# A change to a kernel

A Trainium2 kernel in raw Bass. Each change is traced through the code before it is run; then its result is given, and at the end why.

## The inputs

From the reference program:

~~~python
D_MODEL = 1024
BATCH = 1
SEQ = 256
DEPTH = 2
HEAD_DIM = 64
N_HEADS_SB = 8
N_HEADS_RET = 8
N_HEADS_SWA = 16
N_KV_SWA = 4
WINDOW = 128
Q_BLOCK = 128
RET_CHUNK = 128
ROPE_THETA = 10000.0
N_GROUPS = 4
EXPERTS_PER_GROUP = 8
N_EXPERTS = N_GROUPS * EXPERTS_PER_GROUP
TOP_K_IN_GROUP = 2
D_EXPERT = 512
MOE_BLOCK = 256
EPS = 1e-6
W_SB = N_HEADS_SB * HEAD_DIM
W_RET = N_HEADS_RET * HEAD_DIM
IN_AB = 3 * W_SB + 4 * W_RET
OUT_AB = W_SB + W_RET
W_Q_SWA = N_HEADS_SWA * HEAD_DIM
W_KV_SWA = N_KV_SWA * HEAD_DIM
IN_C = W_Q_SWA + 2 * W_KV_SWA
N_EVEN = (DEPTH + 1) // 2
N_ODD = DEPTH // 2
kernel_name = 'hybrid_sb_retnet_swa_hmoe'
_drawn_inputs = setup_inputs
def setup_inputs(seed: int = 0) -> dict:
    key = jax.random.key(seed)
    ks = jax.random.split(key, 20)
    f32 = jnp.float32
    nrm = lambda k, shape, fan_in: jax.random.normal(k, shape, f32) * (fan_in ** -0.5)
    return {
        'x': jax.random.normal(ks[0], (BATCH, SEQ, D_MODEL), f32),
        'attn_norm_g': 1.0 + 0.02 * jax.random.normal(ks[1], (DEPTH, D_MODEL), f32),
        'ffn_norm_g': 1.0 + 0.02 * jax.random.normal(ks[2], (DEPTH, D_MODEL), f32),
        'w_in_ab': nrm(ks[3], (N_EVEN, D_MODEL, IN_AB), D_MODEL),
        'w_out_ab': nrm(ks[4], (N_EVEN, OUT_AB, D_MODEL), OUT_AB),
        'ret_gn_g': 1.0 + 0.02 * jax.random.normal(ks[5], (N_EVEN, W_RET), f32),
        'w_in_c': nrm(ks[6], (N_ODD, D_MODEL, IN_C), D_MODEL),
        'b_in_c': 0.02 * jax.random.normal(ks[7], (N_ODD, IN_C), f32),
        'sinks': 0.5 * jax.random.normal(ks[8], (N_ODD, N_HEADS_SWA), f32),
        'w_out_c': nrm(ks[9], (N_ODD, W_Q_SWA, D_MODEL), W_Q_SWA),
        'b_out_c': 0.02 * jax.random.normal(ks[10], (N_ODD, D_MODEL), f32),
        'w_group': nrm(ks[11], (DEPTH, D_MODEL, N_GROUPS), D_MODEL),
        'w_expert_router': nrm(ks[12], (DEPTH, D_MODEL, N_EXPERTS), D_MODEL),
        'w_gate': nrm(ks[13], (DEPTH, N_EXPERTS, D_MODEL, D_EXPERT), D_MODEL),
        'w_up': nrm(ks[14], (DEPTH, N_EXPERTS, D_MODEL, D_EXPERT), D_MODEL),
        'w_down': nrm(ks[15], (DEPTH, N_EXPERTS, D_EXPERT, D_MODEL), D_EXPERT),
        'final_norm_g': 1.0 + 0.02 * jax.random.normal(ks[16], (D_MODEL,), f32),
    }
def setup_inputs(seed=0):
    import zlib
    import numpy as np
    out = dict(_drawn_inputs(seed))
    spreads = {}
    factors = {'sinks': 4.896, 'final_norm_g': 2.864}
    for name, (base, spread) in spreads.items():
        noise = np.random.default_rng([zlib.crc32(name.encode()), seed]).standard_normal(out[name].shape)
        drawn = base * np.exp(spread * noise) if base else spread * noise
        out[name] = __import__('jax').numpy.asarray(drawn.astype(out[name].dtype))
    for name, factor in factors.items():
        out[name] = (out[name] * factor).astype(out[name].dtype)
    return out
~~~

## The kernel

This version passes the check below. Parts that the changes do not touch are left out, as marked.

~~~python
from contextlib import ExitStack
import numpy as np
import concourse.bass as bass
from concourse import mybir
F32 = mybir.dt.float32
I32 = mybir.dt.int32
ALU = mybir.AluOpType
ACT = mybir.ActivationFunctionType
AX_X = mybir.AxisListType.X
P = 128
D = 1024
S = 256
NB = S // P
KD = D // P
HD = 64
HALF = 512
DEPTH = 2
SB_HEADS = 8
SB_GROUPS = SB_HEADS // 2
RET_HEADS = 8
TRI = 384
AB_IN = 7
AB_UNITS = AB_IN + 2
SWA_HEADS = 16
KV_HEADS = 4
C_IN = 3
C_UNITS = C_IN + 2
EXPERTS = 32
# ... lines 29 to 32 left out
CAP = 64
# ... lines 34 to 43 left out
def tables(attn_norm_g, ffn_norm_g, ret_gn_g, w_group, w_expert_router):
    f32 = np.float32
    p, c = np.arange(P)[:, None], np.arange(P)[None, :]
    before = (p < c).astype(f32)
# ... lines 48 to 51 left out
    sin2 = np.concatenate([-sin, sin], 1).reshape(NB, P, HD).transpose(1, 0, 2).reshape(P, -1)
    gains = np.stack([attn_norm_g, ffn_norm_g], 1).reshape(2 * DEPTH, P, KD).transpose(1, 0, 2).reshape(P, -1)
    early = np.concatenate([gains, np.eye(P, dtype=f32), before, before - 1, cos2, sin2], 1)
# ... lines 55 to 60 stand in the diff
    router = np.concatenate([w_group, w_expert_router], 2).reshape(DEPTH, P, KD, ROUTER)
    router = router.transpose(1, 0, 2, 3).reshape(P, -1)
    gn_gain = ret_gn_g[0].reshape(4, P).T
    late = np.concatenate([router, gn_gain, swa, np.tile(row, (P, 1))], 1)
    return early.astype(f32), late.astype(f32), decay.reshape(P, -1).astype(f32)
def hybrid_trunk(nc, x, w_in_ab, w_out_ab, w_in_c, b_in_c, sinks, w_out_c, b_out_c, w_gate, w_up, w_down,
                 final_norm_g, early_table, late_table, decay_table, out):
    ctx = ExitStack()
    with ctx:
# ... lines 70 to 77 left out
        hnT = sb("hnT", [P, KD, S])
# ... lines 79 to 93 left out
        def carve(*shape, at=None):
            n = int(np.prod(shape))
            lo = pos[0] if at is None else at
            if at is None:
                pos[0] += n
            assert lo + n <= 16800
            v = arena[:, lo:lo + n]
            if len(shape) == 2:
                v = v.rearrange("p (a b) -> p a b", a=shape[0])
            if len(shape) == 3:
                v = v.rearrange("p (a b c) -> p a b c", a=shape[0], b=shape[1])
            return v
        sb_qT, sb_kT, sb_v = carve(SB_GROUPS, S), carve(SB_GROUPS, S), carve(NB, HALF)
        sb_w = carve(4, TRI)
        r_q, r_k, r_v, r_gate = (carve(NB, HALF) for _ in range(4))
# ... lines 109 to 127 stand in the diff
        xeT = carve(KD, P)
# ... lines 129 to 135 stand in the diff
            v = tmp[:, spent[0]:spent[0] + n]
            spent[0] += n
            if len(shape) == 2:
# ... lines 139 to 154 left out
        for table, parts in ((early, EARLY), (late, LATE)):
            lo = 0
# ... lines 157 to 160 left out
        ident, before, neg_from = spot["ident"], spot["before"], spot["neg_from"]
# ... lines 162 to 166 left out
        bank = [ctx.enter_context(nc.psum_tensor(f"bank{i}", [P, HALF], F32)) for i in range(8)]
# ... lines 168 to 176 left out
        normed = sem("normed")
        h_done = sem("h_done")
        out_ready = sem("out_ready")
# ... lines 180 to 191 stand in the diff
        for l in range(DEPTH):
            m = {n: sem(f"m{l}_{n}") for n in (
                "logits", "group_less", "group_exp", "second", "second_exp", "chosen", "ranked", "fullest",
# ... lines 195 to 200 left out
        w_ab_v = w_in_ab[0].rearrange("(p k) n -> p k n", k=KD)
        w_c_v = w_in_c[0].rearrange("(p k) n -> p k n", k=KD)
        wo_ab_v = w_out_ab[0].rearrange("(u c p) n -> u p c n", u=2, p=P)
# ... lines 204 to 209 stand in the diff
            return ring[:, s, :].rearrange("p (c n) -> p c n", c=4)
        def c_slot(u):
            return (AB_UNITS + u) % RING
        def moe_slot(l, j):
            return (AB_UNITS + l * C_UNITS + j) % RING
        def flat(v):
            return v.rearrange("p a b -> p (a b)")
# ... lines 217 to 230 left out
        def of_block(t, b):
            return t[:, b * P:(b + 1) * P]
# ... lines 233 to 237 left out
        def head_rows(t, head, chunk=None):
            off = (head % 2) * HD
            return t[off:off + HD, head // 2 if chunk is None else chunk, :]
# ... lines 241 to 294 left out
        def _(pool):
            steps = [0]
# ... lines 297 to 312 left out
                pool.tensor_tensor(flat(dst), flat(rope_a), flat(rope_b), ALU.add).then_inc(ab["roped"], 1)
# ... lines 314 to 332 left out
            for u in range(C_IN):
                heads = SB_HEADS if u else KV_HEADS
# ... lines 335 to 350 left out
        def _(act):
            steps = [0]
# ... lines 353 to 367 left out
            act.dma_start(flat(decay), decay_table).then_inc(decay_in, 16)
            def evac(u, dst, func, scale):
                act.wait_ge(ab["used"], u + 1)
                for j in range(2):
                    op = act.activation(dst[j], bank[2 * (u % 2) + j][:], func, scale=scale)
                op.then_inc(ab["act_evac"], 1)
            def chunks(t):
                return [flat(t[:, 2 * j:2 * j + 2, :]) for j in range(2)]
            def blocks(t):
                return [t[:, b, :] for b in range(NB)]
# ... lines 378 to 396 left out
            log1p(2)
            evac(5, blocks(r_v), ACT.Copy, 1.0)
# ... lines 399 to 409 stand in the diff
                act.activation(g_exp, g_less, ACT.Exp).then_inc(m["group_exp"], 1)
                act.wait_ge(m["second"], 1)
                act.activation(e_ratio, e_max2, ACT.Exp).then_inc(m["second_exp"], 1)
                def silu(i, first=False):
                    act.wait_ge(m["used"], 3 * i + 1)
                    if not first:
                        act.wait_ge(m["hidden"], i)
                    act.activation(e_silu, bank[6][:], ACT.Silu).then_inc(m["silu"], 1)
                def copy_hidden(i):
                    act.wait_ge(m["h_turned"], i + 1)
                    act.activation(flat(e_hT), bank[6][:], ACT.Copy).then_inc(m["hT"], 1)
                def copy_last(i):
                    act.wait_ge(m["used"], 3 * i)
                    act.activation(e_y[:, HALF:D], bank[5][:], ACT.Copy).then_inc(m["y_high"], 1)
                    act.wait_ge(m["pickT"], i)
                    act.activation(pick_wT, bank[7][:, 0:S], ACT.Copy).then_inc(m["pickT_sb"], 1)
# ... lines 426 to 435 left out
            act.dma_start(sinks_b[:], row_bcast(sinks, SWA_HEADS)).then_inc(bias_in, 16)
            act.dma_start(c_bin, row_bcast(b_in_c, C_IN * HALF)).then_inc(bias_in, 16)
            act.dma_start(c_bout, row_bcast(b_out_c, D)).then_inc(bias_in, 16)
            act.dma_start(final_gain, row_bcast(final_norm_g, D)).then_inc(bias_in, 16)
            experts(0)
            mean_squares(2)
            def turn_in(done, n, dst, banks, scale, signal):
                act.wait_ge(done, n)
                for j in range(2):
                    op = act.activation(flat(dst[:, 2 * j:2 * j + 2, :]), bank[banks[j]][:], ACT.Copy, scale=scale)
                op.then_inc(signal, 1)
            def prob(t):
                act.wait_ge(cc["masked"], t + 1)
                if t >= 2:
                    act.wait_ge(cc["p_turned"], t - 1)
# ... lines 451 to 453 left out
                op.then_inc(cc["prob"], 1)
                if t % 4 == 3:
                    act.wait_ge(cc["sink"], t // 4 + 1)
# ... lines 457 to 471 stand in the diff
        @block.tensor
        def _(pe):
            def turn(dst, src):
                return pe.transpose(dst, src, ident)
            def turn_normed(n):
                if n == 0:
                    pe.wait_ge(early_in, 16)
                for b in range(NB):
                    pe.wait_ge(rms_done, NB * n + b + 1)
                    for k in range(KD):
                        op = turn(of_block(bank[4 + 2 * b + k // 4], k % 4), hr[:, b, k, :])
# ... lines 483 to 493 stand in the diff
                s = u % RING
# ... lines 495 to 502 stand in the diff
                else:
                    for c in range(4):
                        for k in range(KD):
                            op = pe.matmul(dst[c // 2][:, (c % 2) * S:(c % 2 + 1) * S],
# ... lines 507 to 525 stand in the diff
                    pe.wait_ge(ones_set, 2)
                for s in range(2):
                    dst, t = bank[4 + 2 * (g % 2) + s], sb_w[:, 2 * (g % 2) + s, :]
                    for cols, src, m in (((0, S), (0, S), neg_from), ((P, S), (S, TRI), neg_ones[:]),
                                         ((S, TRI), (S, TRI), neg_from)):
                        op = pe.matmul(dst[:, cols[0]:cols[1]], m, t[:, src[0]:src[1]], start=False, stop=True,
                                       skip_group_check=True)
                op.then_inc(ab["cum"], 1)
            def stick_values(g):
# ... lines 535 to 549 stand in the diff
            in_proj(2)
            stick_scores(0)
            in_proj(3)
# ... lines 553 to 557 left out
            stick_scores(2)
            in_proj(5)
# ... lines 560 to 614 stand in the diff
                    op = turn(of_block(bank[2 + b], c), r_c[:, b, c * P:(c + 1) * P])
# ... lines 616 to 626 stand in the diff
                for b in range(NB):
                    for k in range(KD):
                        op = pe.matmul(bank[0][:, b * CAP:b * CAP + ROUTER], hnT[:, k, b * P:(b + 1) * P],
# ... lines 630 to 644 left out
                def both(i, kind, dst, lhsT, steps, cols):
                    for s in range(2):
                        pe.wait_ge(m["landed"][2 * kind + s], 16 * (i + 1))
                    unit = [(slot_out if kind == 2 else slot_in)(moe_slot(l, 2 * kind + s)) for s in range(2)]
                    for q in range(steps):
                        for s in range(2):
                            rows = slice(s * CAP, (s + 1) * CAP)
# ... lines 652 to 660 left out
                def combine(i, first=False, last=False):
# ... lines 662 to 664 left out
                    for b in range(NB):
                        for half in range(2):
                            op = pe.matmul(bank[2 * b + half][:], pick_wT[:, b * P:(b + 1) * P],
                                           e_y[:, half * HALF:(half + 1) * HALF], start=first, stop=last,
                                           skip_group_check=True)
                    if last:
                        op.then_inc(m["combined"], 1)
                def pair(i, first=False, second=False, final=False):
# ... lines 673 to 680 left out
                    both(i, 1, bank[7], xeT, KD, slice(0, DE)).then_inc(m["used"], 1)
# ... lines 682 to 696 left out
                    both(i, 2, bank[5], e_hT, MH, slice(HALF, D)).then_inc(m["used"], 1)
# ... lines 698 to 707 left out
                pair(last, final=True)
                turn_weights(n)
                combine(n, last=True)
# ... lines 711 to 727 stand in the diff
                    for b in range(NB):
                        lo = (c % 2) * S + b * P
# ... lines 730 to 795 stand in the diff
        def _(dve):
            steps = [0]
            def link(op):
                steps[0] += 1
                op.then_inc(dve_step, 1)
                dve.wait_ge(dve_step, steps[0])
            def norm(n):
                for b in range(NB):
                    dve.wait_ge(rooted, NB * n + b + 1)
                    if n < 2 * DEPTH:
                        dve.tensor_scalar(hr[:, b].rearrange("p k c -> p c k"),
                                          h[:, b, :].rearrange("p (c k) -> p c k", k=KD), rstd[:, n, b:b + 1], None,
                                          ALU.mult).then_inc(rms_done, 1)
                    else:
                        dve.scalar_tensor_tensor(out=flat(hr[:, b]), in0=h[:, b, :], scalar=rstd[:, n, b:b + 1],
                                                 in1=final_gain, op0=ALU.mult, op1=ALU.mult).then_inc(out_ready, 1)
            def spread_normed(n):
                dve.wait_ge(early_in, 16)
                for b in range(NB):
                    for q in range(2):
                        dve.wait_ge(turned, 4 * n + 2 * b + q + 1)
                        dve.tensor_tensor(hnT[:, 4 * q:4 * q + 4, b * P:(b + 1) * P],
                                          bank[4 + 2 * b + q][:].rearrange("p (k c) -> p k c", k=4),
                                          spread(gains[:, n, 4 * q:4 * q + 4], P), ALU.mult).then_inc(normed, 1)
# ... lines 820 to 834 left out
            def concat(g):
# ... lines 836 to 838 left out
                op.then_inc(ab["cat"], 1)
            def rotate(v):
                dve.wait_ge(ab["used"], 4 + v)
                if v:
                    dve.wait_ge(ab["roped"], v)
                for b in range(NB):
                    src = bank[2 * ((3 + v) % 2) + b][:]
# ... lines 846 to 848 left out
                op.then_inc(ab["rope_mul"], 1)
# ... lines 850 to 862 left out
            dve.wait_ge(ab["rq_turned"], 1)
            for j in range(2):
                op = dve.tensor_copy(flat(r_qT[:, 2 * j:2 * j + 2, :]), bank[2 + j][:])
            op.then_inc(ab["rq"], 1)
# ... lines 867 to 880 stand in the diff
            dve.tensor_reduce(gn_sum[:, 0], by_head[0], AX_X, ALU.add)
            link(dve.tensor_reduce(gn_sum[:, 1], by_head[1], AX_X, ALU.add))
# ... lines 883 to 891 left out
            dve.wait_ge(ab["act_evac"], 5)
            dve.tensor_tensor(flat(r_c), flat(r_c), flat(r_gate), ALU.mult).then_inc(ab["gn"], 1)
# ... lines 894 to 898 left out
            def residual(b, banks):
                for half in range(2):
                    cols = slice(half * HALF, (half + 1) * HALF)
                    op = dve.tensor_tensor(h[:, b, cols], h[:, b, cols], bank[banks[2 * b + half]][:], ALU.add)
                op.then_inc(h_done, 1)
            dve.wait_ge(ab["out"], 1)
            residual(0, OUT_BANKS)
            dve.wait_ge(ab["used"], AB_UNITS)
            residual(1, OUT_BANKS)
            def experts(l):
# ... lines 909 to 951 left out
                rows = rank.rearrange("p b g e -> p b (g e)")
# ... lines 953 to 955 left out
                for j in range(PASSES):
                    cols = slice(j * EXPERTS, (j + 1) * EXPERTS)
# ... lines 958 to 1011 left out
            experts(0)
            norm(2)
# ... lines 1014 to 1020 stand in the diff
                for b in range(NB):
                    op = dve.tensor_tensor(c_in[:, b, :], bank[2 * (u % 2) + b][:], c_bin[:, C_COLS[u]:C_COLS[u] + HALF],
                                           ALU.add)
                op.then_inc(cc["biased"], 1)
                dve.wait_ge(cc["biased"], u + 1)
                if u == 0:
                    dve.tensor_copy(c_v, c_in[:, :, w:2 * w])
                for b in range(NB):
# ... lines 1029 to 1034 stand in the diff
                else:
                    for copy in range(2):
                        for b in range(NB):
                            op = dve.tensor_tensor(
                                c_k[:, b].rearrange("p (h a c) -> p h a c", h=KV_HEADS, a=2)[:, :, copy, :],
# ... lines 1040 to 1045 stand in the diff
                    dve.wait_ge(cc["prob"], t - 1)
                for b, cols in enumerate((slice(0, P), slice(P, TRI))):
                    op = dve.tensor_tensor_reduce(out=c_s[:, t % 2, cols], in0=bank[4 + t % 2][:, cols],
                                                  in1=swa_mask[:, cols], scale=1.0, scalar=sink_neg[:, t:t + 1],
                                                  op0=ALU.add, op1=ALU.min, accum_out=c_min[:, t, b:b + 1])
                op.then_inc(cc["masked"], 1)
                if t % 4 == 3:
                    dve.wait_ge(cc["masked"], t + 1)
                    dve.tensor_tensor(c_den[:, t - 3:t + 1, :], c_min[:, t - 3:t + 1, :],
                                      spread(sink_neg[:, t - 3:t + 1], NB), ALU.subtract).then_inc(cc["sink"], 1)
            def copy_p(t):
                dve.wait_ge(cc["p_turned"], t + 1)
                if t >= 2:
                    dve.wait_ge(cc["o"], t - 1)
                dve.tensor_copy(c_pT[:, t % 2, :], bank[6 + t % 2][:, 0:TRI]).then_inc(cc["pT"], 1)
            def normalise(g):
                hs = slice(4 * g, 4 * g + 4)
                dve.wait_ge(cc["prob"], 4 * g + 4)
                dve.wait_ge(cc["sink_exp"], g + 1)
                link(dve.tensor_tensor(c_den[:, hs, :], c_den[:, hs, :], c_sum[:, hs, :], ALU.add))
                link(dve.reciprocal(c_den[:, hs, :], c_den[:, hs, :]))
                dve.wait_ge(cc["o"], 4 * g + 4)
                for b in range(NB):
                    op = dve.tensor_tensor(c_o[:, b, g * S:(g + 1) * S].rearrange("p (h e) -> p h e", e=HD),
# ... lines 1070 to 1092 stand in the diff
            norm(4)
_INS = ["x", "w_in_ab", "w_out_ab", "w_in_c", "b_in_c", "sinks", "w_out_c", "b_out_c", "w_gate", "w_up",
        "w_down", "final_norm_g"]
# ... lines 1096 to 1107 left out
~~~

## The check

Each version is built for the chip and then run in the instruction-level simulator with its race detector on. The run must end, and the outputs must be finite and agree with the reference within bounds. A version can fail by a data race, a semaphore race, a deadlock, NaN or inf, wrong values, a read of memory that it has not written, or a refusal by the build. The simulator fills memory that was never written with NaN and refuses most reads of bytes that still belong to an earlier tile.

## Change 1, to the kernel above

~~~diff
--- before.py
+++ after.py
@@ -55,6 +55,7 @@
     log_g = np.log(f32(1.0) - f32(2.0) ** (f32(-5.0) - np.arange(RET_HEADS, dtype=f32)))
     ahead = np.arange(S, dtype=f32)[None, None, :] - np.arange(P, dtype=f32)[:, None, None]
     decay = np.where(ahead >= 0, np.exp(log_g[None, :, None] * np.maximum(ahead, 0)), 0) * HD ** -0.5
+    decay = np.concatenate([decay, decay[:, :, 0:P]], 2)
     diag = np.where(c <= p, 0, BIG)
     swa = np.concatenate([diag, np.where(c > p, 0, BIG), diag], 1)
     row = np.concatenate([np.arange(CAP), np.arange(GROUPS, 0, -1), np.arange(PER_GROUP, 0, -1)])
@@ -109,19 +110,19 @@
         rope_a, rope_b = carve(NB, HALF), carve(NB, HALF)
         r_w = carve(2, TRI)
         catT = carve(KD, S)
-        decay = carve(RET_HEADS, S)
-        r_qT = hnT[:, 0:4, :]
-        r_kT = hnT[:, 4:8, :]
+        decay = carve(RET_HEADS, TRI)
+        r_qT, r_kT = sb_qT, sb_kT
         r_c, r_sq = rope_a, rope_b
+        r_oT = r_sq.rearrange("p b c -> p (b c)").rearrange("p (c n) -> p c n", c=4)
         pos[0] = 0
         c_q, c_k, c_v = carve(NB, D), carve(NB, KV_HEADS * 2 * HD), carve(NB, KV_HEADS * HD)
         c_in, c_a, c_b = carve(NB, HALF), carve(NB, HALF), carve(NB, HALF)
         c_kT = carve(KV_HEADS, S)
         c_s, c_p, c_pT = carve(2, TRI), carve(2, TRI), carve(2, TRI)
         c_o = carve(NB, D)
+        c_qT = [carve(4, S), hnT[:, 0:4, :]]
         c_min, c_sum, c_den = (carve(SWA_HEADS, NB) for _ in range(3))
         c_bin, c_bout = carve(C_IN * HALF), carve(D)
-        c_qT = hnT
         attT = carve(KD, S, at=0)
         pos[0] = 0
         pick, pick_w = carve(NB, P), carve(NB, P)
@@ -129,7 +130,7 @@
         e_silu, e_h, e_hT = carve(DE), carve(DE), carve(MH, P)
         e_y = carve(D)
         pick_wT = carve(S)
-        final_gain = carve(D, at=15700)
+        final_gain = carve(D, at=15776)
         spent = [0]
         def small(*shape):
             n = int(np.prod(shape))
@@ -180,12 +181,13 @@
         out_done = sem("out_done")
         ab = {n: sem("ab_" + n) for n in (
             "used", "act_evac", "rope_mul", "roped", "z", "log1p", "softplus", "cum", "expw",
-            "weights", "av", "cat", "rq_turned", "rk_turned", "rq", "rk", "inner", "decayed", "ret_o",
+            "weights", "av", "cat", "rq_turned", "rk_turned", "rq", "rk", "inner", "decayed", "ret_o", "oT", "ret_turned",
             "gn", "gn_var", "gn_root", "gn_turned", "gn_cat", "out")}
         ab_landed = [sem(f"ab_landed{i}") for i in range(RING)]
         cc = {n: sem("c_" + n) for n in (
             "used", "biased", "rope_swap", "roped", "k_turned", "k", "q_turned", "q", "scores", "masked",
-            "prob", "sink", "sink_exp", "p_turned", "pT", "o", "o_norm", "o_turned", "att_act", "att_dve",
+            "prob", "sink", "sink_exp", "p_turned", "pT", "o", "o_norm", "low_turned", "att_low", "high_turned",
+            "att_high_act", "att_high_dve",
             "out", "bias_h")}
         c_landed = [sem(f"c_landed{i}") for i in range(C_UNITS)]
         moe = []
@@ -204,6 +206,7 @@
         wo_c_v = w_out_c[0].rearrange("(u c p) n -> u p c n", u=2, p=P)
         C_COLS = [2 * HALF, 0, HALF]
         OUT_BANKS = [0, 1, 6, 7]
+        C_OUT_BANKS = [2, 3, 6, 7]
         def slot_in(s):
             return ring[:, s, :].rearrange("p (k n) -> p k n", k=KD)
         def slot_out(s):
@@ -399,11 +402,14 @@
             stick_weights(2)
             log1p(3)
             stick_weights(3)
-            evac(6, blocks(r_gate), ACT.Silu, 1.0)
             act.wait_ge(ab["rk_turned"], 1)
             for j in range(2):
-                op = act.activation(flat(r_kT[:, 2 * j:2 * j + 2, :]), bank[4 + j][:], ACT.Copy)
+                op = act.activation(flat(r_kT[:, 2 * j:2 * j + 2, :]), bank[2 + j][:], ACT.Copy)
             op.then_inc(ab["rk"], 1)
+            evac(6, blocks(r_gate), ACT.Silu, 1.0)
+            for j in range(2):
+                act.wait_ge(ab["ret_o"], 2 * j + 2)
+                act.activation(flat(r_oT[:, 2 * j:2 * j + 2, :]), bank[4 + j][:], ACT.Copy).then_inc(ab["oT"], 1)
             def experts(l):
                 m = moe[l]
                 act.wait_ge(m["group_less"], 1)
@@ -457,15 +463,21 @@
                     act.activation(c_den[:, t - 3:t + 1, :], c_den[:, t - 3:t + 1, :],
                                    ACT.Exp).then_inc(cc["sink_exp"], 1)
             turn_in(cc["k_turned"], 1, c_kT, (6, 7), 1.0, cc["k"])
-            turn_in(cc["q_turned"], 1, c_qT[:, 0:4, :], (4, 5), -(HD ** -0.5), cc["q"])
+            turn_in(cc["q_turned"], 1, c_qT[0], (4, 5), -(HD ** -0.5), cc["q"])
+            def low(b):
+                act.wait_ge(cc["low_turned"], b + 1)
+                act.activation(attT[:, 0:4, b * P:(b + 1) * P], bank[1][:].rearrange("p (c n) -> p c n", c=4),
+                               ACT.Copy).then_inc(cc["att_low"], 1)
             for t in range(SWA_HEADS):
-                if t == 6:
-                    turn_in(cc["q_turned"], 2, c_qT[:, 4:8, :], (2, 3), -(HD ** -0.5), cc["q"])
+                if t == 8:
+                    turn_in(cc["q_turned"], 2, c_qT[1], (2, 3), -(HD ** -0.5), cc["q"])
+                if t == 14:
+                    low(0)
                 prob(t)
-            for b in range(NB):
-                act.wait_ge(cc["o_turned"], 2 * b + 2)
-                act.activation(attT[:, 4:8, b * P:(b + 1) * P], bank[3 + 2 * b][:].rearrange("p (c n) -> p c n", c=4),
-                               ACT.Copy).then_inc(cc["att_act"], 1)
+            low(1)
+            act.wait_ge(cc["high_turned"], 1)
+            act.activation(attT[:, 4:8, 0:P], bank[4][:].rearrange("p (c n) -> p c n", c=4),
+                           ACT.Copy).then_inc(cc["att_high_act"], 1)
             mean_squares(3)
             experts(1)
             mean_squares(4)
@@ -483,11 +495,11 @@
                         if k % 4 == 3:
                             op.then_inc(turned, 1)
                 pe.wait_ge(normed, 4 * (n + 1))
-            def project(dst, unit):
-                for b in range(NB):
-                    for k in range(KD):
-                        op = pe.matmul(dst[b][:], hnT[:, k, b * P:(b + 1) * P], unit[:, k, :],
-                                       start=(k == 0), stop=(k == KD - 1))
+            def project(dst, unit, steps=range(NB * KD)):
+                for step in steps:
+                    b, k = divmod(step, KD)
+                    op = pe.matmul(dst[b][:], hnT[:, k, b * P:(b + 1) * P], unit[:, k, :],
+                                   start=(k == 0), stop=(k == KD - 1))
                 return op
             turn_normed(0)
             def in_proj(u):
@@ -495,8 +507,8 @@
                 pe.wait_ge(ab_landed[s], 16 * (u // RING + 1))
                 if u in (2, 3, 4):
                     pe.wait_ge(ab["act_evac"], u - 1)
-                if u in (5, 6):
-                    pe.wait_ge(ab["rope_mul"], u - 4)
+                if u == 5:
+                    pe.wait_ge(ab["rope_mul"], 1)
                 dst = bank[2 * (u % 2):2 * (u % 2) + 2]
                 if u >= 2:
                     op = project(dst, slot_in(s))
@@ -507,19 +519,19 @@
                                            slot_in(s)[:, k, c * P:(c + 1) * P], hnT[:, k, :],
                                            start=(k == 0), stop=(k == KD - 1))
                 op.then_inc(ab["used"], 1)
-            def triangle(dst, kT, qT):
-                pe.matmul(dst[:, 0:S], kT[:, 0:P], qT, start=True, stop=True, skip_group_check=True)
-                return pe.matmul(dst[:, S:TRI], kT[:, P:S], qT[:, P:S], start=False, stop=True,
-                                 skip_group_check=True)
+            def triangles(dst, kT, qT, pair):
+                heads = [(dst[s], head_rows(kT, 2 * pair + s), head_rows(qT, 2 * pair + s)) for s in range(2)]
+                for d, k, q in heads:
+                    pe.matmul(d[:, 0:S], k[:, 0:P], q, start=True, stop=True, skip_group_check=True)
+                for d, k, q in heads:
+                    op = pe.matmul(d[:, S:TRI], k[:, P:S], q[:, P:S], start=False, stop=True, skip_group_check=True)
+                return op
             def stick_scores(g):
                 if g == 0:
                     pe.wait_ge(ab["act_evac"], 2)
                 if g >= 2:
                     pe.wait_ge(ab["cat"], g - 1)
-                for s in range(2):
-                    head = 2 * g + s
-                    op = triangle(bank[4 + 2 * (g % 2) + s], head_rows(sb_kT, head), head_rows(sb_qT, head))
-                op.then_inc(ab["z"], 1)
+                triangles(bank[4 + 2 * (g % 2):6 + 2 * (g % 2)], sb_kT, sb_qT, g).then_inc(ab["z"], 1)
             def stick_sums(g):
                 pe.wait_ge(ab["softplus"], 2 * g + 2)
                 if g == 0:
@@ -535,15 +547,12 @@
                 pe.wait_ge(ab["weights"], 2 * g + 2)
                 if g == 0:
                     pe.wait_ge(ab["act_evac"], 3)
-                for s in range(2):
-                    head = 2 * g + s
-                    t = sb_w[:, 2 * (g % 2) + s, :]
-                    rows = slice(s * HD, (s + 1) * HD)
-                    v = [sb_v[:, b, head * HD:(head + 1) * HD] for b in range(NB)]
-                    lo, hi = (bank[4 + 2 * (g % 2) + b][rows, TRI:HALF] for b in range(NB))
-                    pe.matmul(lo, v[0], t[:, 0:P], start=True, stop=True)
-                    pe.matmul(hi, v[0], t[:, P:S], start=True, stop=False)
-                    op = pe.matmul(hi, v[1], t[:, S:TRI], start=False, stop=True)
+                for b, cols, to in ((0, slice(0, P), 0), (0, slice(P, S), 1), (1, slice(S, TRI), 1)):
+                    for s in range(2):
+                        head = 2 * g + s
+                        op = pe.matmul(bank[4 + 2 * (g % 2) + to][s * HD:(s + 1) * HD, TRI:HALF],
+                                       sb_v[:, b, head * HD:(head + 1) * HD], sb_w[:, 2 * (g % 2) + s, cols],
+                                       start=(b == 0), stop=(b == to))
                 op.then_inc(ab["av"], 1)
             in_proj(0)
             in_proj(1)
@@ -560,55 +569,64 @@
             stick_values(1)
             stick_sums(2)
             stick_scores(3)
-            in_proj(6)
+            def turn_r(src):
+                for c in range(4):
+                    for b in range(NB):
+                        lo = (c % 2) * S + b * P
+                        op = turn(bank[2 + c // 2][:, lo:lo + P], src[:, b, c * P:(c + 1) * P])
+                return op
+            pe.wait_ge(ab_landed[0], 32)
+            pe.wait_ge(ab["rope_mul"], 2)
+            project(bank[0:2], slot_in(0), range(0, 10))
+            pe.wait_ge(ab["act_evac"], 4)
+            pe.wait_ge(ab["roped"], 2)
+            turn_r(r_q).then_inc(ab["rq_turned"], 1)
             stick_values(2)
             stick_sums(3)
-            pe.wait_ge(ab["act_evac"], 4)
-            pe.wait_ge(ab["roped"], 2)
-            for c in range(4):
-                for b in range(NB):
-                    op = turn(bank[2 + c // 2][:, (c % 2) * S + b * P:(c % 2) * S + (b + 1) * P],
-                              r_q[:, b, c * P:(c + 1) * P])
-            op.then_inc(ab["rq_turned"], 1)
-            pe.wait_ge(ab["cat"], 3)
-            for c in range(4):
-                for b in range(NB):
-                    op = turn(bank[4 + c // 2][:, (c % 2) * S + b * P:(c % 2) * S + (b + 1) * P],
-                              r_k[:, b, c * P:(c + 1) * P])
-            op.then_inc(ab["rk_turned"], 1)
+            project(bank[0:2], slot_in(0), range(10, 16)).then_inc(ab["used"], 1)
+            pe.wait_ge(ab["rq"], 1)
+            turn_r(r_k).then_inc(ab["rk_turned"], 1)
             stick_values(3)
-            def inner(head):
-                if head == 0:
-                    pe.wait_ge(ab["rq"], 1)
+            def inner(pair):
+                if pair == 0:
                     pe.wait_ge(ab["rk"], 1)
-                if head >= 2:
-                    pe.wait_ge(ab["decayed"], head - 1)
-                triangle(bank[2 + head % 2], head_rows(r_kT, head),
-                         head_rows(r_qT, head)).then_inc(ab["inner"], 1)
-            def ret_values(head):
-                pe.wait_ge(ab["decayed"], head + 1)
-                t = r_w[:, head % 2, :]
-                cols = slice(head * HD, (head + 1) * HD)
-                pe.matmul(bank[4][:, cols], t[:, 0:P], r_v[:, 0, cols], start=True, stop=True)
-                pe.matmul(bank[5][:, cols], t[:, P:S], r_v[:, 0, cols], start=True, stop=False)
-                pe.matmul(bank[5][:, cols], t[:, S:TRI], r_v[:, 1, cols], start=False,
-                          stop=True).then_inc(ab["ret_o"], 1)
+                else:
+                    pe.wait_ge(ab["decayed"], 2 * pair)
+                triangles(bank[2:4], r_kT, r_qT, pair).then_inc(ab["inner"], 1)
+            def ret_values(pair):
+                pe.wait_ge(ab["decayed"], 2 * pair + 2)
+                if pair == 0:
+                    pe.wait_ge(ab["cat"], 3)
+                for b, frm, to in ((0, slice(0, S), slice(0, S)), (1, slice(S, TRI), slice(P, S))):
+                    for s in range(2):
+                        head = 2 * pair + s
+                        dst = bank[4 + pair // 2][s * HD:(s + 1) * HD, (pair % 2) * S:(pair % 2 + 1) * S]
+                        op = pe.matmul(dst[:, to], r_v[:, b, head * HD:(head + 1) * HD], r_w[:, s, frm],
+                                       start=(b == 0), stop=(b == 1), skip_group_check=True)
+                op.then_inc(ab["ret_o"], 1)
+            def out_proj(t, banks, b, unit, part, steps=range(8)):
+                for step in steps:
+                    half, c = step // 4, 4 * part + step % 4
+                    op = pe.matmul(bank[banks[2 * b + half]][:], t[:, c, b * P:(b + 1) * P],
+                                   unit[:, c % 4, half * HALF:(half + 1) * HALF], start=(c == 0), stop=(c == KD - 1))
+                return op
             inner(0)
-            for head in range(1, RET_HEADS):
-                inner(head)
-                ret_values(head - 1)
-            ret_values(RET_HEADS - 1)
-            def out_proj(t, c, b, half, unit):
-                return pe.matmul(bank[OUT_BANKS[2 * b + half]][:], t[:, c, b * P:(b + 1) * P],
-                                 unit[:, c % 4, half * HALF:(half + 1) * HALF], start=(c == 0), stop=(c == KD - 1))
             pe.wait_ge(ab_landed[1], 32)
             pe.wait_ge(ab["act_evac"], 5)
-            pe.wait_ge(ab["cat"], 4)
+            for pair in range(4):
+                if pair < 3:
+                    inner(pair + 1)
+                ret_values(pair)
+                if pair == 0:
+                    pe.wait_ge(ab["cat"], 4)
+                out_proj(catT, OUT_BANKS, 0, slot_out(1), 0, range(pair, pair + 1))
+            pe.wait_ge(ab["oT"], 2)
             for b in range(NB):
-                for half in range(2):
-                    for c in range(4):
-                        op = out_proj(catT, c, b, half, slot_out(1))
-            op.then_inc(ab["used"], 1)
+                for c in range(4):
+                    op = turn(of_block(bank[2 + b], c), r_oT[:, c, b * P:(b + 1) * P])
+            op.then_inc(ab["ret_turned"], 1)
+            out_proj(catT, OUT_BANKS, 0, slot_out(1), 0, range(4, 8))
+            out_proj(catT, OUT_BANKS, 1, slot_out(1), 0).then_inc(ab["used"], 1)
             pe.wait_ge(ab["gn"], 1)
             for b in range(NB):
                 for c in range(4):
@@ -616,11 +634,8 @@
             op.then_inc(ab["gn_turned"], 1)
             pe.wait_ge(ab_landed[2], 32)
             pe.wait_ge(ab["gn_cat"], 1)
-            for b in range(NB):
-                for half in range(2):
-                    for c in range(4, 8):
-                        op = out_proj(catT, c, b, half, slot_out(2))
-                op.then_inc(ab["out"] if b == 0 else ab["used"], 1)
+            out_proj(catT, OUT_BANKS, 0, slot_out(2), 1).then_inc(ab["out"], 1)
+            out_proj(catT, OUT_BANKS, 1, slot_out(2), 1).then_inc(ab["used"], 1)
             def experts(l):
                 m = moe[l]
                 pe.wait_ge(late_in, 16)
@@ -711,17 +726,16 @@
             turn_normed(1)
             experts(0)
             turn_normed(2)
-            for u in range(C_IN):
+            for u in range(2):
                 pe.wait_ge(c_landed[u], 16)
-                if u == 2:
-                    pe.wait_ge(cc["biased"], 1)
-                project(bank[2 * (u % 2):2 * (u % 2) + 2], slot_in(c_slot(u))).then_inc(cc["used"], 1)
-            pe.wait_ge(cc["roped"], 1)
-            for c in range(4):
-                for b in range(NB):
-                    op = turn(bank[6 + c // 2][:, (c % 2) * S + b * P:(c % 2) * S + (b + 1) * P],
-                              c_k[:, b, c * P:(c + 1) * P])
-            op.then_inc(cc["k_turned"], 1)
+                project(bank[2 * u:2 * u + 2], slot_in(c_slot(u))).then_inc(cc["used"], 1)
+                if u == 0:
+                    pe.wait_ge(cc["roped"], 1)
+                    for c in range(4):
+                        for b in range(NB):
+                            op = turn(bank[6 + c // 2][:, (c % 2) * S + b * P:(c % 2) * S + (b + 1) * P],
+                                      c_k[:, b, c * P:(c + 1) * P])
+                    op.then_inc(cc["k_turned"], 1)
             def turn_q(j, banks):
                 pe.wait_ge(cc["roped"], j + 2)
                 for c in range(4):
@@ -730,66 +744,104 @@
                         op = turn(bank[banks[c // 2]][:, lo:lo + P],
                                   c_q[:, b, j * HALF + c * P:j * HALF + (c + 1) * P])
                 op.then_inc(cc["q_turned"], 1)
-            turn_q(0, (4, 5))
-            def swa_scores(t):
-                if t < 2:
+            def high_q(lo, hi):
+                return project(bank[0:2], slot_in(c_slot(2)), range(lo, hi))
+            def swa_scores(pair):
+                if pair == 0:
                     pe.wait_ge(cc["k"], 1)
                     pe.wait_ge(cc["q"], 1)
                 else:
-                    pe.wait_ge(cc["masked"], t - 1)
-                if t == SWA_HEADS // 2:
+                    pe.wait_ge(cc["masked"], 2 * pair)
+                if pair == SWA_HEADS // 4:
                     pe.wait_ge(cc["q"], 2)
-                qT, kT = head_rows(c_qT, t), head_rows(c_kT, t, t // 4)
-                dst = bank[4 + t % 2]
-                pe.matmul(dst[:, 0:P], qT[:, 0:P], kT[:, 0:P], start=True, stop=True)
-                pe.matmul(dst[:, P:TRI], qT[:, P:S], kT, start=True, stop=True).then_inc(cc["scores"], 1)
-            def turn_p(t):
-                pe.wait_ge(cc["prob"], t + 1)
-                if t >= 2:
-                    pe.wait_ge(cc["pT"], t - 1)
-                for j in range(3):
-                    op = turn(of_block(bank[6 + t % 2], j), c_p[:, t % 2, j * P:(j + 1) * P])
-                op.then_inc(cc["p_turned"], 1)
-            def swa_values(t):
-                g = t // 4
-                pe.wait_ge(cc["pT"], t + 1)
-                if t == 0:
+                heads = [(bank[4 + s], head_rows(c_qT[pair // 4], s, pair % 4), head_rows(c_kT, s, pair // 2)) for s in range(2)]
+                for dst, qT, kT in heads:
+                    pe.matmul(dst[:, 0:P], qT[:, 0:P], kT[:, 0:P], start=True, stop=True)
+                for dst, qT, kT in heads:
+                    pe.matmul(dst[:, P:TRI], qT[:, P:S], kT, start=True, stop=True).then_inc(cc["scores"], 1)
+            def turn_p(pair):
+                for t in (2 * pair, 2 * pair + 1):
+                    pe.wait_ge(cc["prob"], t + 1)
+                    if t >= 2:
+                        pe.wait_ge(cc["pT"], t - 1)
+                    for j in range(3):
+                        op = turn(of_block(bank[6 + t % 2], j), c_p[:, t % 2, j * P:(j + 1) * P])
+                    op.then_inc(cc["p_turned"], 1)
+            def swa_values(pair):
+                g = pair // 2
+                if pair == 0:
                     pe.wait_ge(cc["biased"], 3)
-                if t % 4 == 0 and g >= 2:
-                    pe.wait_ge(cc["o_norm"], g - 1)
-                pT, dst, cols = c_pT[:, t % 2, :], bank[g % 2], slice(g * HD, (g + 1) * HD)
-                lo, hi = (dst[:, b * S + (t % 4) * HD:b * S + (t % 4 + 1) * HD] for b in range(NB))
-                pe.matmul(lo, pT[:, 0:P], c_v[:, 0, cols], start=True, stop=True)
-                pe.matmul(hi, pT[:, P:S], c_v[:, 0, cols], start=True, stop=False)
-                pe.matmul(hi, pT[:, S:TRI], c_v[:, 1, cols], start=False, stop=True).then_inc(cc["o"], 1)
-            for t in range(SWA_HEADS + 3):
-                if t < SWA_HEADS:
-                    swa_scores(t)
-                if 2 <= t < SWA_HEADS + 2:
-                    turn_p(t - 2)
-                if t >= 3:
-                    swa_values(t - 3)
-                if t == 3:
-                    turn_q(1, (2, 3))
+                if pair == 4:
+                    pe.wait_ge(cc["o_norm"], 1)
+                if pair == 6:
+                    pe.wait_ge(cc["att_low"], 2)
+                for t in (2 * pair, 2 * pair + 1):
+                    pe.wait_ge(cc["pT"], t + 1)
+                    pT, dst, cols = c_pT[:, t % 2, :], bank[g % 2], slice(g * HD, (g + 1) * HD)
+                    lo, hi = (dst[:, b * S + (t % 4) * HD:b * S + (t % 4 + 1) * HD] for b in range(NB))
+                    pe.matmul(lo, pT[:, 0:P], c_v[:, 0, cols], start=True, stop=True)
+                    pe.matmul(hi, pT[:, P:S], c_v[:, 0, cols], start=True, stop=False)
+                    pe.matmul(hi, pT[:, S:TRI], c_v[:, 1, cols], start=False, stop=True).then_inc(cc["o"], 1)
+            def turn_low(b):
+                if b == 0:
+                    pe.wait_ge(cc["o_norm"], 2)
+                else:
+                    pe.wait_ge(cc["att_low"], 1)
+                for c in range(4):
+                    op = turn(of_block(bank[1], c), c_o[:, b, c * P:(c + 1) * P])
+                op.then_inc(cc["low_turned"], 1)
+            def out_low(lo, hi):
+                return out_proj(attT, C_OUT_BANKS, 0, slot_out(c_slot(3)), 0, range(lo, hi))
+            pe.wait_ge(c_landed[2], 16)
+            pe.wait_ge(cc["biased"], 1)
+            high_q(0, 7)
+            turn_q(0, (4, 5))
+            high_q(7, 9)
+            swa_scores(0)
+            high_q(9, 12)
+            swa_scores(1)
+            turn_p(0)
+            high_q(12, 16).then_inc(cc["used"], 1)
+            swa_scores(2)
+            turn_p(1)
+            swa_values(0)
+            swa_scores(3)
+            turn_p(2)
+            swa_values(1)
+            turn_q(1, (2, 3))
+            swa_scores(4)
+            turn_p(3)
+            swa_values(2)
+            swa_scores(5)
+            turn_p(4)
+            swa_values(3)
+            swa_scores(6)
+            turn_p(5)
+            swa_values(4)
+            swa_scores(7)
+            turn_p(6)
+            turn_low(0)
+            swa_values(5)
+            pe.wait_ge(c_landed[3], 16)
+            pe.wait_ge(cc["att_low"], 1)
+            out_low(0, 2)
+            turn_low(1)
+            turn_p(7)
+            out_low(2, 5)
+            swa_values(6)
+            out_low(5, 8)
+            swa_values(7)
+            out_proj(attT, C_OUT_BANKS, 1, slot_out(c_slot(3)), 0).then_inc(cc["used"], 1)
             pe.wait_ge(cc["o_norm"], 4)
             for b in range(NB):
-                for c in range(KD):
-                    op = turn(of_block(bank[2 + 2 * b + c // 4], c % 4), c_o[:, b, c * P:(c + 1) * P])
-                    if c % 4 == 3:
-                        op.then_inc(cc["o_turned"], 1)
-            for part in range(2):
-                pe.wait_ge(c_landed[C_IN + part], 16)
-                if part == 0:
-                    pe.wait_ge(cc["att_dve"], 2)
-                else:
-                    pe.wait_ge(cc["att_act"], 2)
-                for b in range(NB):
-                    for half in range(2):
-                        for c in range(4 * part, 4 * part + 4):
-                            op = out_proj(attT, c, b, half, slot_out(c_slot(C_IN + part)))
-                    if part and b == 0:
-                        op.then_inc(cc["out"], 1)
-                op.then_inc(cc["used"], 1)
+                for c in range(4):
+                    op = turn(of_block(bank[4 + b], c), c_o[:, b, (4 + c) * P:(5 + c) * P])
+                op.then_inc(cc["high_turned"], 1)
+            pe.wait_ge(c_landed[4], 16)
+            pe.wait_ge(cc["att_high_act"], 1)
+            out_proj(attT, C_OUT_BANKS, 0, slot_out(c_slot(4)), 1).then_inc(cc["out"], 1)
+            pe.wait_ge(cc["att_high_dve"], 1)
+            out_proj(attT, C_OUT_BANKS, 1, slot_out(c_slot(4)), 1).then_inc(cc["used"], 1)
             turn_normed(3)
             experts(1)
         @block.vector
@@ -867,14 +919,13 @@
             concat(3)
             dve.wait_ge(decay_in, 16)
             for head in range(RET_HEADS):
-                dve.wait_ge(ab["inner"], head + 1)
+                dve.wait_ge(ab["inner"], head // 2 + 1)
                 if head >= 2:
-                    dve.wait_ge(ab["ret_o"], head - 1)
-                dve.tensor_tensor(r_w[:, head % 2, 0:S], bank[2 + head % 2][:, 0:S], decay[:, head, :], ALU.mult)
-                dve.tensor_tensor(r_w[:, head % 2, S:TRI], bank[2 + head % 2][:, S:TRI], decay[:, head, 0:P],
+                    dve.wait_ge(ab["ret_o"], head // 2)
+                dve.tensor_tensor(r_w[:, head % 2, :], bank[2 + head % 2][:, 0:TRI], decay[:, head, :],
                                   ALU.mult).then_inc(ab["decayed"], 1)
-            dve.wait_ge(ab["ret_o"], RET_HEADS)
-            by_head = [bank[4 + b][:].rearrange("p (h e) -> p h e", e=HD) for b in range(NB)]
+            dve.wait_ge(ab["ret_turned"], 1)
+            by_head = [bank[2 + b][:].rearrange("p (h e) -> p h e", e=HD) for b in range(NB)]
             heads_of = [t.rearrange("p b (h e) -> p (b h) e", e=HD) for t in (r_c, r_sq)]
             sums = gn_sum.rearrange("p b h -> p (b h)")
             rs = gn_rstd.rearrange("p b h -> p (b h)")
@@ -1014,7 +1065,7 @@
             spread_normed(2)
             dve.wait_ge(bias_in, 64)
             link(dve.tensor_scalar(sink_neg[:], sinks_b[:], -1.0, None, ALU.mult))
-            for u in range(C_IN):
+            def add_bias(u):
                 heads = SB_HEADS if u else KV_HEADS
                 w = heads * HD
                 dve.wait_ge(cc["used"], u + 1)
@@ -1029,6 +1080,8 @@
                     op = dve.tensor_tensor(per_head(c_a[:, b, 0:w], heads), per_head(c_in[:, b, 0:w], heads),
                                            over_heads(cos[:, b, :], heads), ALU.mult)
                 link(op)
+            def add_swapped(u):
+                w = (SB_HEADS if u else KV_HEADS) * HD
                 dve.wait_ge(cc["rope_swap"], u + 1)
                 if u:
                     op = dve.tensor_tensor(c_q[:, :, (u - 1) * HALF:u * HALF], c_a, c_b, ALU.add)
@@ -1040,6 +1093,9 @@
                                 c_a[:, b, 0:w].rearrange("p (h c) -> p h c", c=HD),
                                 c_b[:, b, 0:w].rearrange("p (h c) -> p h c", c=HD), ALU.add)
                 op.then_inc(cc["roped"], 1)
+            for u in range(2):
+                add_bias(u)
+                add_swapped(u)
             def masked(t):
                 dve.wait_ge(cc["scores"], t + 1)
                 if t >= 2:
@@ -1070,23 +1126,27 @@
                                            bank[g % 2][:, b * S:(b + 1) * S].rearrange("p (h e) -> p h e", e=HD),
                                            spread(c_den[:, hs, b], HD), ALU.mult)
                 op.then_inc(cc["o_norm"], 1)
-            for t in range(SWA_HEADS + 3):
-                if t < SWA_HEADS:
-                    masked(t)
-                if 2 <= t < SWA_HEADS + 2:
-                    copy_p(t - 2)
-                if t >= 7 and t % 4 == 3:
-                    normalise((t - 7) // 4)
+            for pair in range(SWA_HEADS // 2 + 1):
+                if pair < SWA_HEADS // 2:
+                    masked(2 * pair)
+                    masked(2 * pair + 1)
+                if pair > 0:
+                    copy_p(2 * pair - 2)
+                    copy_p(2 * pair - 1)
+                if pair == 1:
+                    add_bias(2)
+                if pair == 2:
+                    add_swapped(2)
+                if pair >= 4 and pair % 2 == 0:
+                    normalise(pair // 2 - 2)
             normalise(3)
-            for b in range(NB):
-                dve.wait_ge(cc["o_turned"], 2 * b + 1)
-                dve.tensor_copy(attT[:, 0:4, b * P:(b + 1) * P],
-                                bank[2 + 2 * b][:].rearrange("p (c n) -> p c n", c=4)).then_inc(cc["att_dve"], 1)
+            dve.wait_ge(cc["high_turned"], 2)
+            dve.tensor_copy(attT[:, 4:8, P:S], bank[5][:].rearrange("p (c n) -> p c n", c=4)).then_inc(cc["att_high_dve"], 1)
             dve.wait_ge(cc["bias_h"], 1)
             dve.wait_ge(cc["out"], 1)
-            residual(0, OUT_BANKS)
+            residual(0, C_OUT_BANKS)
             dve.wait_ge(cc["used"], C_UNITS)
-            residual(1, OUT_BANKS)
+            residual(1, C_OUT_BANKS)
             norm(3)
             spread_normed(3)
             experts(1)
~~~

### Trace

1. Hunks in order.
- Host: `decay` widened from 256 to 384 columns per head.
- Carves: `decay` (8,384); `r_qT, r_kT` moved onto `sb_qT, sb_kT`; `r_oT` on `r_sq` = `rope_b`; `c_qT` is now a list, carve(4,S) plus `hnT[:, 0:4]`; `final_gain` at 15776.
- Semaphores: `oT`, `ret_turned`, `low_turned`, `att_low`, `high_turned`, `att_high_act`, `att_high_dve` in; `o_turned`, `att_act`, `att_dve` out. `C_OUT_BANKS` = 2,3,6,7.
- ACT: `r_kT` from banks 2,3, before `evac(6)`; `r_oT` from banks 4,5; `low(b)` from bank 1; one high copy from bank 4.
- PE: split `project`; paired `triangles`; reordered `stick_values`; unit 6 inlined in two parts; `turn_r`; transposed `ret_values`; sliced `out_proj`; paired SWA pipeline.
- DVE: one decay multiply; `by_head` in banks 2,3; `add_bias`/`add_swapped` split; paired loop; `attT` high copy from bank 5.

2. Space. AB: 3·1024 + 1536 + 4·1024 + 2048 + 768 + 2048 + 3072 = 16640 floats, under 16800 by 640 bytes. C: 2048+1024+512+3072+1024+2304+2048+1024+96+1536+1024 = 15712. `final_gain` spans 15776 to 16800, clear of `c_bout`, and meets the assert exactly. It now overlays `decay` up to 16640. Could its DMA land while decay is read? `c_bout` (old 13664..14688) already overlaid the old `decay` (13568..15616) and is issued just before on the same queue; the guard for both is in left-out lines, so the new overlap has the same exposure as one that ran.

3. `r_qT` over `sb_qT`. Could `stick_scores(3)` still read it? It precedes `turn_r(r_q)` on PE, whose last transpose raises `rq_turned`; the Trainium skill's TensorE page says matmuls complete in program order. DVE waits `rq_turned`, ACT waits `rk_turned`, so both writes follow the last read.

4. Unit 6. `ab_landed[0]` at 32 with slot 0 matches 6 % RING for RING = 6. Banks 0,1 were read by `rotate(1)`: `rope_mul` 2 is awaited. Steps 0..9 cover b=0 and k=0,1 of b=1; 10..15 finish b=1; nothing else writes bank 1 between. `used` becomes 7, which `evac(6)` needs.

5. Banks 2,3: unit 5 evacuated (`act_evac` 4), `r_q` turned, copied by DVE (`rq` 1 awaited), `r_k` turned, copied by ACT (`rk` 1 awaited in `inner(0)`), then scores. Each reuse has its wait.

6. Deadlock around that move? DVE's left-out stretch before `rq_turned` could include concat(2), needing `av` 3. PE issues `stick_values(2)`, `stick_sums(3)` and the rest of unit 6 before it waits `rq`, which is everything PE formerly issued ahead of `rq_turned`. ACT reaches `stick_weights(3)` after `cum` 4, then `rk_turned`, then `evac(6)`; PE waits `rk` before `act_evac` 5. No cycle.

7. Paired row tiles. `triangles` sends partitions 0..63 to one bank and 64..127 to the next; different row tiles never share a bank. The Trainium skill's PSUM page forbids only the shared case. `swa_scores` likewise uses banks 4 and 5.

8. `stick_values` opens the `hi` group for rows 0..63, then starts rows 64..127 of that bank. Does the second start clear the first's bits? The skill's PSUM page puts the zero region at bank × written quadrants: quadrants 0,1 and 2,3 are independent. Start/stop run (T,T), (T,F), (F,T) per s, correct sums. No `skip_group_check` here; a group check coarser than quadrants is a residual doubt only.

9. `ret_values(pair)`: out = v.T @ w, rows s·64, columns (pair%2)·256. b=0 writes 256 columns with start; b=1 adds keys 128..255 into queries 128..255. Pair 1's start clears bank 4 bits only after pair 0 is complete. Banks 4,5 were free by `cat` 3. DVE: heads 0,1 wait `inner` 1; head 2 waits `inner` 2 and `ret_o` 1; head 7 waits 4 and 3. The third decay block is columns 0..127, the same values as the removed second multiply.

10. `r_oT` in `rope_b`: pool's last read is before `roped` 2, awaited by PE before `ret_o` can rise. ACT copies bank 4 at `ret_o` 2 and bank 5 at 4. PE waits `oT` 2, turns chunk c for query block b to bank 2+b, giving head·64+e order. `decayed` 8 cleared banks 2,3. DVE overwrites `r_sq` only after `ret_turned`.

11. `out_proj` steps 0..3 go to bank 0, 4..7 to bank 1, after `act_evac` 5 and `cat` 4; b=1 uses 6,7 after concat(3). `used` 8 and 9 remain in unit order.

12. C start: unit 0 in banks 0,1, unit 1 in 2,3. `high_q(0, 7)` waits `biased` 1. `add_bias(2)` waits `used` 3, raised by `high_q(12, 16)` before PE waits `masked` 4. `c_in` and `c_a` of unit 1 are consumed before `roped` 2 in DVE order, and `rope_swap` 2 was awaited.

13. First trips: scores(0) waits `k`,`q`; scores(1) `masked` 2; turn_p(0) `prob` 1,2; scores(2) `masked` 4; values(0) `biased` 3, `pT` 2. DVE pair 1 does masked 2,3, copies 0,1, then the bias, satisfying these. Copy 2 waits `o` 1, raised by values(0) first.

14. Middle: scores(4) waits `masked` 8 and `q` 2. `turn_q(1)` waits `roped` 3 from DVE pair 2; ACT passes prob(7) with `p_turned` 6, then copies banks 2,3 into `hnT`. `high_q` read `hnT` earlier on PE. values(4) waits `o_norm` 1 for bank 0; normalise(0) needs only `o` 4.

15. Last: turn_low(0) waits `o_norm` 2, from DVE pair 6 with `o` 8. ACT low(0) precedes prob(14). turn_low(1) waits `att_low` 1. ACT then runs prob(14), prob(15) (`p_turned` 13,14 from turn_p(6)), then low(1). values(6) waits `att_low` 2 before rewriting bank 1. Could copy 14 block this? It needs `p_turned` 15 and `o` 13; PE issues turn_p(7) and values(6) without waiting on `pT` 15. No cycle.

16. `attT` covers exactly `c_q` (0..2048); its last read, turn_q(1), is before `low_turned`. Banks 2,3 are free by `q` 2, banks 6,7 by `pT` 15,16, banks 4,5 by `o_norm` 4. `high_turned` rises once per b. The b=0 output waits `att_high_act`, b=1 `att_high_dve`. `cc["used"]` ends at 5 = C_UNITS, and residual uses `C_OUT_BANKS`.

17. Weighing: no printed line fails. The riskiest access is values(6) writing bank 1 after ACT's second low copy, closed by `pe.wait_ge(cc["att_low"], 2)`. Next come the open-group pattern of step 8 and the unseen DMA guard of step 2. The forecast is a pass.

Verdict before the run: it passes the check (chance of passing: 85 in 100).

### Result

The version passed the check.

## Why change 1 passed

A near version failed with a data race:

~~~text
RaceCondition: Single-core race (core 0)
WRITE(hnT) without proper synchronization with prior op READ(hnT) which is PE instruction #221, but this WRITE is only synchronized with PE instructions through #220.
Prior Instruction I-891 :  PE Matmult out=[dt.float32@bank1_set:[[512, 128], [1, 512]]] in=[dt.float32@ring_set+1024:[[24576, 128], [1, 512]], dt.float32@hnT_set+640:[[2048, 128], [1, 128]]] start_tensor_calc=False stop_tensor_calc=False tile_size=(128, 128) tile_position=(0, 0) 
Current Instruction I-2349 : DVE TensorCopy out=[dt.float32@hnT_set+512:[[2048, 128], [1, 512]]] in=[dt.float32@bank3_set:[[512, 128], [1, 512]]]  update:S[ab_rq]++1
~~~

From that version to this one (the hunks that bear on the fault; 3 others are left out):

~~~diff
--- before.py
+++ after.py
@@ -112,6 +112,5 @@
         catT = carve(KD, S)
         decay = carve(RET_HEADS, TRI)
-        r_qT = hnT[:, 0:4, :]
-        r_kT = hnT[:, 4:8, :]
+        r_qT, r_kT = sb_qT, sb_kT
         r_c, r_sq = rope_a, rope_b
         r_oT = r_sq.rearrange("p b c -> p (b c)").rearrange("p (c n) -> p c n", c=4)
@@ -122,7 +121,7 @@
         c_s, c_p, c_pT = carve(2, TRI), carve(2, TRI), carve(2, TRI)
         c_o = carve(NB, D)
+        c_qT = [carve(4, S), hnT[:, 0:4, :]]
         c_min, c_sum, c_den = (carve(SWA_HEADS, NB) for _ in range(3))
         c_bin, c_bout = carve(C_IN * HALF), carve(D)
-        c_qT = hnT
         attT = carve(KD, S, at=0)
         pos[0] = 0
@@ -465,5 +464,5 @@
                                    ACT.Exp).then_inc(cc["sink_exp"], 1)
             turn_in(cc["k_turned"], 1, c_kT, (6, 7), 1.0, cc["k"])
-            turn_in(cc["q_turned"], 1, c_qT[:, 0:4, :], (4, 5), -(HD ** -0.5), cc["q"])
+            turn_in(cc["q_turned"], 1, c_qT[0], (4, 5), -(HD ** -0.5), cc["q"])
             def low(b):
                 act.wait_ge(cc["low_turned"], b + 1)
@@ -1067,5 +1066,5 @@
             dve.wait_ge(bias_in, 64)
             link(dve.tensor_scalar(sink_neg[:], sinks_b[:], -1.0, None, ALU.mult))
-            for u in range(C_IN):
+            def add_bias(u):
                 heads = SB_HEADS if u else KV_HEADS
                 w = heads * HD
@@ -1082,4 +1081,6 @@
                                            over_heads(cos[:, b, :], heads), ALU.mult)
                 link(op)
+            def add_swapped(u):
+                w = (SB_HEADS if u else KV_HEADS) * HD
                 dve.wait_ge(cc["rope_swap"], u + 1)
                 if u:
@@ -1093,4 +1094,7 @@
                                 c_b[:, b, 0:w].rearrange("p (h c) -> p h c", c=HD), ALU.add)
                 op.then_inc(cc["roped"], 1)
+            for u in range(2):
+                add_bias(u)
+                add_swapped(u)
             def masked(t):
                 dve.wait_ge(cc["scores"], t + 1)
@@ -1130,4 +1134,8 @@
                     copy_p(2 * pair - 2)
                     copy_p(2 * pair - 1)
+                if pair == 1:
+                    add_bias(2)
+                if pair == 2:
+                    add_swapped(2)
                 if pair >= 4 and pair % 2 == 0:
                     normalise(pair // 2 - 2)
~~~

The easiest place to break is the split of unit 6. `project(bank[0:2], slot_in(0), range(10, 16))` reads `hnT` after `turn_r(r_q).then_inc(ab["rq_turned"], 1)`, and that semaphore releases DVE to write `r_qT`. `r_qT, r_kT = sb_qT, sb_kT` keeps the write away from `hnT`. The new home is safe: `stick_scores(3)`, the last reader of `sb_qT`, stands before `turn_r(r_q)`, and the TensorE page of the Trainium skill has matmuls complete in program order.

The near version had `r_qT = hnT[:, 0:4, :]`. Its message names PE #221 reading `hnT_set+640` into bank1. 640 is 2·256 + 128, so k=2, b=1, which is step 10, the first of `range(10, 16)`. The DVE TensorCopy writes `hnT_set+512` from bank3, the j=1 half of the `r_qT` copy, ordered only through #220. The message supplies the rule: a write must be synchronized with the prior read.

Two later faults there are likely but not run. `turn_in` into `c_qT[:, 0:4, :]` met `high_q(7, 9)` and later reads of `hnT`; `carve(4, S)` removes that. DVE's `for u in range(C_IN)` awaited `used` 3 before any `masked`, while PE awaited `masked` 2 before `high_q(12, 16)`; `add_bias(2)` at pair 1 breaks that cycle.

On a chip. No chip run of this version is shown, and a pass in the simulator leaves that open.

The trace in hindsight. The forecast was right. Steps 3 and 4 carry it, but only in part: step 3 clears the new home of `r_qT`, and step 4 tests banks 0 and 1. Neither asks who still reads `hnT` after `rq_turned`, the hazard the change removes. Steps 12 and 13 do close the used/masked ordering, and step 14 closes the second half of `c_qT`.

False: step 14, "normalise(0) needs only `o` 4". It also waits `prob` 4 and `sink_exp` 1; ACT raises both before `t == 8`, so nothing breaks.

The result settles for the simulator step 8's doubt about a group check and step 2's about the `final_gain` overlay. Step 2 rested on left-out lines, and step 4's RING = 6 was inferred.

To carry over. When a projection is split around a transpose whose semaphore releases another engine's write, check that the write's destination is not the operand the remaining matmuls still read. When the destination moves, find the last reader of its new home.
